# A change to a kernel

A Trainium2 kernel in Tile. Each change is traced through the code before it is run; then its result is given, and at the end why.

## The inputs

From the reference program:

~~~python
D_MODEL = 1024
BATCH = 1
SEQ = 512
DEPTH = 2
EXPAND = 2
D_INNER = EXPAND * D_MODEL
CHUNK = 128
NORM_EPS = 1e-6
S5_WIDTH = D_INNER // 2
S5_GROUP = 16
S5_GROUPS = S5_WIDTH // S5_GROUP
S5_STATE = 64
SSD_WIDTH = D_INNER - S5_WIDTH
SSD_HEAD_DIM = 64
SSD_HEADS = SSD_WIDTH // SSD_HEAD_DIM
SSD_GROUPS = 2
SSD_REP = SSD_HEADS // SSD_GROUPS
SSD_STATE = 128
SSD_CONV = 4
SSD_CONV_DIM = SSD_WIDTH + 2 * SSD_GROUPS * SSD_STATE
AB_PROJ = D_INNER + S5_WIDTH + SSD_CONV_DIM + SSD_HEADS
RET_HEADS = 4
RET_QK_DIM = D_MODEL // RET_HEADS
RET_V_DIM = D_INNER // RET_HEADS
RET_PROJ = 2 * RET_HEADS * RET_QK_DIM + 2 * D_INNER
ROPE_BASE = 10000.0
N_EVEN = (DEPTH + 1) // 2
N_ODD = DEPTH // 2
kernel_name = 's5_ssd_retention_hybrid'
F32 = jnp.float32
_first_inputs = setup_inputs
_narrow_inputs = setup_inputs
~~~

The reference program's inputs, by name, type and shape:

~~~text
x: float32 [1, 512, 1024]
layer_norm_w: float32 [2, 1024]
ab_w_in: float32 [1, 1024, 4624]
s5_lam_re: float32 [1, 64, 64]
s5_lam_im: float32 [1, 64, 64]
s5_log_dt: float32 [1, 64]
s5_b_re: float32 [1, 64, 64, 16]
s5_b_im: float32 [1, 64, 64, 16]
s5_c_re: float32 [1, 64, 16, 64]
s5_c_im: float32 [1, 64, 16, 64]
s5_d: float32 [1, 1024]
s5_glu_w: float32 [1, 1024, 1024]
s5_glu_b: float32 [1, 1024]
ssd_conv_w: float32 [1, 4, 1536]
ssd_conv_b: float32 [1, 1536]
ssd_dt_bias: float32 [1, 16]
ssd_a_log: float32 [1, 16]
ssd_d: float32 [1, 16]
ssd_norm_w: float32 [1, 1024]
ab_w_out: float32 [1, 2048, 1024]
ret_w_in: float32 [1, 1024, 6144]
ret_gn_w: float32 [1, 2048]
ret_gn_b: float32 [1, 2048]
ret_w_out: float32 [1, 2048, 1024]
final_norm_w: float32 [1024]
~~~

## The kernel

This version passes the check below. Parts that the changes do not touch are left out, as marked.

~~~python
import math
from contextlib import ExitStack, contextmanager
import numpy as np
import concourse.bass as bass
import concourse.tile as tile
from concourse import mybir
from concourse.masks import make_identity
from concourse._compat import with_exitstack
F32 = mybir.dt.float32
F32R = mybir.dt.float32r
I32 = mybir.dt.int32
AF = mybir.ActivationFunctionType
ALU = mybir.AluOpType
P = 128
SEQ = 512
D = 1024
KD = D // P
EPS = 1e-6
NC4 = SEQ // P
T5 = 8
NK = SEQ // T5
BUFS = {'x': 16, 'v': 17, 'm': 20, 's': 4, 'p': 5, 'f': 8}
POOL_P = ((1, 1), (2, 1), (3, 1))
WARM = 11
SPLIT = [f"z{m}" for m in range(16)] + [f"u{m}" for m in range(2, 8)]
SILU_Z = tuple(range(8, 16))
GELU_P = ()
AX, AZ = 200, 600
KEEP = (2, 3)
POOL_Z = (7,)
VEC_X = ((0, 0), (1, 0), (0, 1), (1, 1))
ORDER = """x8 x10 d0 x9 x11 q0 x0 x1 x2 x3 e0 b0 x4 x5 x6 x7 w0 a0 s0 u2 u3 k0 b1 s1 z0 z1 a1 c0 s2 z2 z3 u4 u5 k1 b2
 s3 z4 z5 a2 c1 z6 z7 n0 n1 u6 u7 k2 b3 a3 c2 o0 o1 z8 z9 z10 z11 k3 o2 o3 c3 z12 z13 z14 z15 o4 o5 p0 p1 p2 p3 o6 o7 p4 p5 p6 p7"""
MAGIC = 12582912.0
LOG2E = 1.4426950408889634
LN2_HI = 0.693359375
LN2_LO = -2.12194440e-4
TWO_PI_1 = 6.28125
TWO_PI_2 = 0.0019350051879882812
TWO_PI_3 = 2.0 * math.pi - 6.28125 - 0.0019350051879882812
@with_exitstack
def trunk_kernel(ctx: ExitStack, tc: tile.TileContext, a: dict, out: bass.AP):
    nc = tc.nc
    vec, act, pool, pe, sp = nc.vector, nc.scalar, nc.gpsimd, nc.tensor, nc.sync
    cp = ctx.enter_context(tc.tile_pool(name="cp", bufs=1))
    wq = ctx.enter_context(tc.tile_pool(name="wq", bufs=2))
    hp = ctx.enter_context(tc.tile_pool(name="hp", bufs=1))
    wp = ctx.enter_context(tc.tile_pool(name="wp", bufs=2))
    tp = ctx.enter_context(tc.tile_pool(name="tp", bufs=1))
    sv = ctx.enter_context(tc.tile_pool(name="sv", bufs=1))
    sm = ctx.enter_context(tc.tile_pool(name="sm", bufs=1))
    pp = ctx.enter_context(tc.tile_pool(name="pp", bufs=4, space=bass.MemoryType.PSUM))
    dp = ctx.enter_context(tc.tile_pool(name="dp", bufs=1, space=bass.MemoryType.DRAM))
    def acc(name):
        return pp.tile([P, 512], F32, name=name, tag="acc", bufs=3)
    def aux(name, tag="a"):
        return pp.tile([P, 512], F32, name=name, tag=tag, bufs=2 if tag == "a" else 3)
    def const(name, shape, src=None):
        t = cp.tile(shape, F32, name=name)
        if src is not None:
            sp.dma_start(t, src)
        return t
    wcount = [0]
    wdma = {}
    def after(name):
        return tc.issue_after(wdma[name])
    @contextmanager
    def rank(v):
        old = tc.cur_priority
        tc.cur_priority = v
        yield
        tc.cur_priority = old
    def rank_w():
        wcount[0] += 1
        return rank(-2000000 + 20 * wcount[0])
    def rank_e():
        return rank(-1000000 + 20 * wcount[0])
    def ld_w(src, name, halves=1, ahead=0):
        raw = wp.tile([P, KD, P], F32, name=name + "w", tag="raw", bufs=3)
        with rank(tc.cur_priority - ahead):
            wdma[name] = sp.dma_start(raw, src).ins
        return split_w(raw, name, halves)
    def split_w(raw, name, halves=1):
        h = wq.tile([P, KD, P], F32R, name=name + "h", tag="wh", bufs=2)
        lo = wq.tile([P, KD, P], F32R, name=name + "l", tag="wl", bufs=2)
        n = KD // halves
        with rank_w():
            for k in range(0, KD, n):
                act.activation(h[:, k:k + n], raw[:, k:k + n], AF.Copy)
                vec.tensor_tensor(lo[:, k:k + n], raw[:, k:k + n], h[:, k:k + n].bitcast(F32), op=ALU.subtract)
        return h, lo
    def mm3(ps, w, xh, xl, ks=range(KD), start=True, stop=True):
        wh, wl = w
        ks = list(ks)
        for i, k in enumerate(ks):
            pe.matmul(ps, wh[:, k, :], xh[k], start=start and i == 0, stop=False)
            pe.matmul(ps, wh[:, k, :], xl[k], start=False, stop=False)
            pe.matmul(ps, wl[:, k, :], xh[k], start=False, stop=stop and i == len(ks) - 1)
    def split(src, th, tl):
        act.activation(th, src, AF.Copy)
        vec.tensor_tensor(tl, src, th.bitcast(F32), op=ALU.subtract)
    lnw = const("lnw", [P, 2, KD])
    ident = cp.tile([P, P], F32, name="ident")
    make_identity(nc, ident)
    ones = cp.tile([P, 1], F32, name="ones")
    vec.memset(ones, 1.0)
    def rsqrt_col(parts, n, name):
        r = sm.tile([P, 8], F32, name=name, tag="rs_col", bufs=2)
# ... lines 109 to 113 left out
        vec.tensor_scalar(y.bitcast(I32), ms.bitcast(I32), 1, None, op0=ALU.logical_shift_right)
        vec.tensor_scalar(ms8, ms, -1.0 / 8192, None, op0=ALU.mult)
        vec.tensor_scalar(y.bitcast(I32), y.bitcast(I32), -1.0, 1597463007.0, op0=ALU.mult, op1=ALU.add)
        vec.scalar_tensor_tensor(t, y, y, ms, op0=ALU.mult, op1=ALU.mult)
        vec.scalar_tensor_tensor(u, t, -3.0, y, op0=ALU.add, op1=ALU.mult)
        vec.scalar_tensor_tensor(t, u, u, ms, op0=ALU.mult, op1=ALU.mult)
        vec.scalar_tensor_tensor(y, t, -12.0, u, op0=ALU.add, op1=ALU.mult)
        vec.scalar_tensor_tensor(t, y, y, ms8, op0=ALU.mult, op1=ALU.mult)
        vec.scalar_tensor_tensor(u, t, 768.0 / 8192, y, op0=ALU.add, op1=ALU.mult)
        return u
    def rsqrt_small(y, ss, n, name, w=4):
        ms = sm.tile([P, w], F32, name=name + "ms", tag="rs_ms", bufs=2, padded_shape=[P, 4])
        vec.tensor_scalar(ms, ss, 1.0 / n, EPS, op0=ALU.mult, op1=ALU.add)
        yi = sm.tile([P, w], I32, name=name + "yi", tag="rs_yi", bufs=2, padded_shape=[P, 4])
        vec.tensor_scalar(yi, ms.bitcast(I32), 1, None, op0=ALU.logical_shift_right)
        vec.tensor_scalar(yi, yi, -1.0, 1597463007.0, op0=ALU.mult, op1=ALU.add)
        cur = yi.bitcast(F32)
        for it in range(3):
            t = sm.tile([P, w], F32, name=f"{name}t{it}", tag="rs_t", bufs=2, padded_shape=[P, 4])
# ... lines 133 to 136 left out
    def rstd(sqs, n, name, bc):
        ps = aux(name + "ps")
        for c in range(NC4):
            for i, s in enumerate(sqs):
                pe.matmul(ps[:, c:c + 1], s[:, c * P:(c + 1) * P], ones,
                          start=i == 0, stop=i == len(sqs) - 1)
        y = sm.tile([P, 4], F32, name=name + "y", tag="rs_y", bufs=4)
        rsqrt_small(y, ps[:, 0:4], n, name)
        pb = aux(name + "pb")
        for c in range(NC4):
            pe.transpose(pb[:, c * P:(c + 1) * P], y[:, c:c + 1].broadcast_to([P, P]), ident)
        act.activation(bc, pb, AF.Copy)
        return y
    def t(tag, name, dt=F32, n=SEQ):
        return (hp if tag in ("x", "m") else tp).tile([P, n], dt, name=name, tag=tag, bufs=BUFS[tag], padded_shape=[P, SEQ + 4 if tag == "p" else SEQ])
    def f(name, shape, dt=F32):
        return tp.tile(shape, dt, name=name, tag="f", bufs=BUFS["f"])
    def big(name, shape):
        return tp.tile(shape, F32, name=name, tag="big", bufs=1)
    hT = []
    def layer0():
        sq = []
        xn = [t("v" if k == KD - 1 else "x", f"xn{k}") for k in range(KD)]
        xs = [t("m", f"x{k}") for k in range(KD)]
        xh, xl = [], []
        wr = [0]
        def ld_raw(src, name, ahead=0):
            tag = ("raw", "wh", "wl")[wr[0] % 3]
            wr[0] += 1
            raw = (wp if tag == "raw" else wq).tile([P, KD, P], F32, name=name + "w", tag=tag, bufs=3 if tag == "raw" else 2)
            wcount[0] += 1
            with rank(tc.cur_priority - ahead):
                wdma[name] = sp.dma_start(raw, src).ins
            return raw
        def mm1(ps, raw, x):
            for k in range(KD):
                pe.matmul(ps, raw[:, k, :], x[k], start=k == 0, stop=k == KD - 1)
        def proj(src, name, tag="acc", ahead=0):
            ps = acc(name) if tag == "acc" else aux(name, tag)
            if name in SPLIT:
                mm3(ps, ld_w(src, name, ahead=ahead), xh, xl)
            else:
                mm1(ps, ld_raw(src, name, ahead), xn)
            return ps
        warm = aux("warm", "b")
        with rank(-4000000):
            for i in range(WARM):
                pe.matmul(warm[:, 0:P], ones.broadcast_to([P, P]), ones.broadcast_to([P, P]), start=True, stop=True)
            act.activation(sv.tile([P, 1], F32, name="warm_act"), ones, AF.Copy)
        rbc = cp.tile([P, SEQ], F32, name="rbc0")
        with rank(-3000000):
            s5pr = t("m", "s5p", n=192).rearrange("p (i w) -> p i w", w=64)
            sp.dma_start(s5pr, a["s5p"])
            sp.dma_start(lnw, a["lnw"])
            w0 = []
            for k in range(KD):
                sp.dma_start(xs[k], a["xT"][k])
                if k == 0:
                    w0 += [ld_raw(a["w_u"][m], f"u{m}") for m in range(1)]
            w0 += [ld_raw(a["w_u"][m], f"u{m}") for m in range(1, 2)]
            for k in range(KD):
                q = t("p", f"xq{k}")
                act.activation(q, xs[k], AF.Square)
                act.activation(xs[k], xs[k], AF.Identity, scale=lnw[:, 0, k:k + 1])
                if k:
                    vec.tensor_tensor(sq[0], sq[0], q, op=ALU.add)
                sq.append(q)
            pu = [acc(f"u{m}") for m in range(2)]
            for k in range(KD):
                pe.matmul(pu[0], w0[0][:, k, :], xs[k], start=k == 0, stop=k == KD - 1)
            rstd(sq[:1], D, "rs0", rbc)
            mm1(pu[1], w0[1], xs)
            for k in range(KD):
                vec.tensor_tensor(xn[k], xs[k], rbc, op=ALU.mult)
        tri = const("tri", [P, P], a["tri"])
        hpar = const("hpar", [P, 2, 16], a["hpar"])
        cvw = const("cvw", [P, 12, 5], a["cvw"])
        chp = const("chp", [P, 4, KD], a["chp"])
        s5 = {}
        u_d = dp.tile([T5, D, NK], F32, name="u_d")
        def parts(_):
            for k in range(KD):
                h, lo = t("x", f"xh{k}", F32R), t("x", f"xl{k}", F32R)
                split(xn[k], h, lo)
                xh.append(h), xl.append(lo)
        def s5_in(m):
            ps = proj(a["w_u"][m], f"u{m}") if m > 1 else pu[m]
            with rank_e():
                us = t("p", f"us{m}")
                ud, sd = us.rearrange("p (t k) -> p t k", t=T5), ps.rearrange("p (k t) -> p t k", t=T5)
                if m > 1:
                    act.activation(ud, sd, AF.Copy)
                else:
                    vec.tensor_tensor(ud, sd, rbc.rearrange("p (k t) -> p t k", t=T5), op=ALU.mult)
                sp.dma_start(u_d[:, m * P:(m + 1) * P, :].rearrange("t c k -> c t k"),
                             us.rearrange("p (t k) -> p t k", t=T5))
        def s5_begin(_):
            s5.update(s5_params(s5pr))
            s5_setup(s5)
        s5_in(0)
        s5_in(1)
        sA = [P, NC4, 16]
        dtn = sv.tile(sA, F32, name="dtn")
        dda = sv.tile(sA, F32, name="dda")
        def steps(_):
            ps_dt = acc("dt")
            raw = wp.tile([P, KD, 16], F32, name="dtw", tag="raw", bufs=3, padded_shape=[P, KD, P])
            sp.dma_start(raw, a["w_dt"])
            for k in range(KD):
                pe.matmul(ps_dt[0:16], raw[:, k], xn[k], start=k == 0, stop=k == KD - 1)
            vT = t("s", "vT")[0:16]
            dtt = t("s", "dtt")[:, 0:384].rearrange("p (i c h) -> p i c h", i=6, c=NC4)
            with rank_e():
                act.activation(vT, ps_dt[0:16], AF.Copy)
            ps_v = aux("ps_v")
            for c in range(NC4):
                pe.transpose(ps_v[:, c * 16:(c + 1) * 16], vT[:, c * P:(c + 1) * P], ident[0:16, 0:16])
            v = dtt[:, 0]
            vec.tensor_tensor(v, ps_v[:, 0:64].rearrange("p (c i) -> p c i", c=NC4),
                              hpar[:, 0, :].unsqueeze(1).broadcast_to(sA), op=ALU.add)
            e = dtt[:, 1]
            vec.scalar_tensor_tensor(e, v, -1.0, v, op0=ALU.mult, op1=ALU.max)
            act.activation(e, e, AF.Exp, scale=-1.0)
            ea = sv.tile([P, 16], F32, name="ea")
# ... lines 261 to 273 left out
            vec.scalar_tensor_tensor(dtn, q, 2.0, v, op0=ALU.mult, op1=ALU.add)
            vec.scalar_tensor_tensor(dda, dtn, -1.0, ea.unsqueeze(1).broadcast_to(sA), op0=ALU.mult, op1=ALU.mult)
        nacs = sv.tile(sA, F32, name="nacs")
        dcd = sv.tile([P, 3, NC4, 16], F32, name="dcd")
        ds, cd, ec = dcd[:, 0], dcd[:, 1], dcd[:, 2]
        at_d = dp.tile([NC4, 16, P], F32, name="at_d")
        def decay(_):
            ps_a = aux("ps_a")
            pe.matmul(ps_a[:, 0:64], tri, dda.rearrange("p c h -> p (c h)"), start=True, stop=True)
            pe.matmul(ps_a[:, 64:128], ones.broadcast_to([P, P]), dda.rearrange("p c h -> p (c h)"), start=True, stop=True)
            vec.tensor_scalar(nacs.rearrange("p c h -> p (c h)"), ps_a[:, 0:64], -1.0, None, op0=ALU.mult)
            vec.tensor_tensor(ds.rearrange("p c h -> p (c h)"), ps_a[:, 64:128], nacs.rearrange("p c h -> p (c h)"), op=ALU.add)
            vec.tensor_copy(cd.rearrange("p c h -> p (c h)"), ps_a[:, 64:128])
            vec.tensor_copy(ec.rearrange("p c h -> p (c h)"), ps_a[:, 0:64])
            dcf = dcd.rearrange("p i c h -> p (i c h)")
            act.activation(dcf, dcf, AF.Exp)
            vec.tensor_tensor(ds, ds, dtn, op=ALU.mult)
            ps_at = aux("ps_at")
            for c in range(NC4):
                pe.matmul(ps_at[0:16, c * P:(c + 1) * P], dda[:, c, :], tri, start=True, stop=True)
            aT = t("s", "aT")[0:16].rearrange("p (c l) -> p c l", c=NC4)
            vec.tensor_copy(aT.rearrange("p c l -> p (c l)"), ps_at[0:16])
            sp.dma_start(at_d.rearrange("c h l -> h c l"), aT)
        xbc = [None] * 12
        def conv(m):
            ps = proj(a["w_xbc"][m], f"xbc{m}", ahead=AX)
            g = t("v", f"cva{m}")
            with rank_e():
                act.activation(g, ps, AF.Identity, scale=cvw[:, m, 3:4], bias=cvw[:, m, 4:5])
                for j in range(2, -1, -1):
                    d = 3 - j
                    vec.scalar_tensor_tensor(g[:, d:], ps[:, 0:SEQ - d], cvw[:, m, j:j + 1], g[:, d:],
                                             op0=ALU.mult, op1=ALU.add)
            act.activation(g, g, AF.Silu)
            xbc[m] = g
        prev = [None, None]
        def ssd(c):
            yb, bT, cT = xbc[0:8], xbc[8:10], xbc[10:12]
            cs = slice(c * P, (c + 1) * P)
            ps_cb = aux(f"cb{c}", "b")
            for gr in range(2):
                pe.matmul(ps_cb[:, gr * P:(gr + 1) * P], bT[gr][:, cs], cT[gr][:, cs], start=True, stop=True)
            cbn = t("s", f"cbn{c}").rearrange("p (i g l) -> p i g l", i=2, g=2)
            cbm, bn = cbn[:, 0], cbn[:, 1]
            vec.tensor_tensor(cbm, ps_cb[:, 0:256].rearrange("p (g l) -> p g l", g=2),
                              tri.unsqueeze(1).broadcast_to([P, 2, P]), op=ALU.mult)
            if c < NC4 - 1:
                ps_b = aux(f"pb{c}", "b")
                for gr in range(2):
                    pe.transpose(ps_b[:, gr * P:(gr + 1) * P], bT[gr][:, cs], ident)
                act.activation(bn.rearrange("p g l -> p (g l)"), ps_b[:, 0:256], AF.Copy)
            for gr in range(2):
                hs = slice(8 * gr, 8 * gr + 8)
                xdt = t("v", f"xdt{c}{gr}").rearrange("p (h d) -> p h d", d=64)
                ps_x = aux(f"px{c}{gr}", "b")
                for i in range(4):
                    pe.transpose(ps_x[:, i * P:(i + 1) * P], xbc[4 * gr + i][:, cs], ident)
                vec.tensor_tensor(xdt, ps_x.rearrange("p (h d) -> p h d", d=64),
                                  dtn[:, c, hs].unsqueeze(2).broadcast_to([P, 8, 64]), op=ALU.mult)
                if c < NC4 - 1:
                    xds = t("v", f"xds{c}{gr}")
                    vec.tensor_tensor(xds.rearrange("p (h d) -> p h d", d=64), ps_x.rearrange("p (h d) -> p h d", d=64),
                                      ds[:, c, hs].unsqueeze(2).broadcast_to([P, 8, 64]), op=ALU.mult)
                    ps_s = aux(f"st{c}{gr}", "b")
                    pe.matmul(ps_s, bn[:, gr, :], xds, start=True, stop=True)
                if c > 0:
                    ps_o = aux(f"yo{c}{gr}", "b")
                    pe.matmul(ps_o, cT[gr][:, cs], prev[gr], start=True, stop=True)
                    yo = t("v", f"yos{c}{gr}")
                    vec.tensor_tensor(yo.rearrange("p (h d) -> p h d", d=64), ps_o.rearrange("p (h d) -> p h d", d=64),
                                      ec[:, c, hs].unsqueeze(2).broadcast_to([P, 8, 64]), op=ALU.mult)
                dec = tp.tile([P, 8, P], F32, name=f"dec{c}{gr}", tag="g", bufs=3)
                sp.dma_start(dec, at_d[c, hs, :].partition_broadcast(P))
                for i in range(8):
                    act.activation(dec[:, i, :], dec[:, i, :], AF.Abs, bias=nacs[:, c, 8 * gr + i:8 * gr + i + 1])
                act.activation(dec, dec, AF.Exp, scale=-1.0)
                vec.tensor_tensor(dec, dec, cbm[:, gr, :].unsqueeze(1).broadcast_to([P, 8, P]), op=ALU.mult)
                ps_y = aux(f"y{c}{gr}", "b")
                for pr in range(4):
                    if c > 0:
                        pe.matmul(ps_y[:, pr * P:(pr + 1) * P], yo[:, pr * P:(pr + 1) * P], ident, start=True, stop=False)
                    for hh in range(2):
                        i = 2 * pr + hh
                        pe.matmul(ps_y[64 * hh:64 * hh + 64, pr * P:(pr + 1) * P], xdt[:, i, :], dec[:, i, :],
                                  start=c == 0, stop=True)
                for pr in range(4):
                    m = 4 * gr + pr
                    vec.scalar_tensor_tensor(yb[m][:, cs], xbc[m][:, cs], chp[:, 0, m:m + 1],
                                             ps_y[:, pr * P:(pr + 1) * P], op0=ALU.mult, op1=ALU.add)
                if c == 0:
                    prev[gr] = t("s", f"prev{gr}")
                    act.activation(prev[gr], ps_s, AF.Copy)
                elif c < NC4 - 1:
                    h_ = prev[gr].rearrange("p (h d) -> p h d", d=64)
                    vec.tensor_tensor(h_, h_, cd[:, c, hs].unsqueeze(2).broadcast_to([P, 8, 64]), op=ALU.mult)
                    vec.tensor_tensor(prev[gr], prev[gr], ps_s, op=ALU.add)
        z_d = dp.tile([16, P, SEQ], F32, name="z_d")
        def gate_in(m):
            ps = proj(a["w_za" if m >= 8 else "w_zb"][m % 8], f"z{m}", ahead=AZ)
            with rank_e():
                zt = t("p", f"z{m}s")
                act.activation(zt, ps, AF.Silu if m in SILU_Z else AF.Copy)
                sp.dma_start(z_d[m], zt)
        y5h, y5l, za = [None] * 8, [None] * 8, [None] * 8
        ybh, ybl = [None] * 8, [None] * 8
        def glu_in(m):
            if za[m - m % 2] is None:
                zp = f(f"za{m}r", [P, 2, SEQ])
                za[m - m % 2:m - m % 2 + 2] = [zp[:, 0], zp[:, 1]]
            zt = za[m]
            sp.dma_start(zt, z_d[8 + m])
            y = s5["y"].get(m)
            if y is None:
                y = t("m", f"y5{m}r")
                sp.dma_start(y, s5["y_d"][m])
            h, lo = t("m", f"y5h{m}", F32R), t("m", f"y5l{m}", F32R)
            if 8 + m not in SILU_Z:
                act.activation(zt, zt, AF.Silu)
            if m // 2 in GELU_P:
                act.activation(y, y, AF.Gelu_apprx_tanh)
            (pool if m in POOL_Z else vec).tensor_tensor(zt, zt, y, op=ALU.mult)
            split(y, h, lo)
            y5h[m], y5l[m] = h, lo
        def ssd_norm(gr):
            yb = xbc[0:8]
            sqs = []
            for i in range(4):
                m = 4 * gr + i
                zt = t("p", f"zb{m}r")
                sp.dma_start(zt, z_d[m])
                if m not in SILU_Z:
                    act.activation(zt, zt, AF.Silu)
                pool.tensor_tensor(yb[m], yb[m], zt, op=ALU.mult)
                act.activation(zt, yb[m], AF.Square)
                if i:
                    pool.tensor_tensor(sqs[0], sqs[0], zt, op=ALU.add)
                sqs.append(zt)
            rg = t("m", f"rg{gr}")
            rstd(sqs[:1], 512, f"rsg{gr}", rg)
            for i in range(4):
                m = 4 * gr + i
                vec.scalar_tensor_tensor(yb[m], yb[m], chp[:, 1, m:m + 1], rg, op0=ALU.mult, op1=ALU.mult)
                h, lo = t("v", f"ybh{m}", F32R), t("s" if m == 7 else "v", f"ybl{m}", F32R)
                split(yb[m], h, lo)
                ybh[m], ybl[m] = h, lo
        h_d = dp.tile([KD, P, SEQ], F32, name="h_d")
        def out_b(m):
            ps = acc(f"ob{m}")
            mm3(ps, ld_w(a["w_o0"][m, 1], f"ob{m}"), ybh, ybl)
            with rank_e():
                x = t("p", f"hb{m}")
                with after(f"ob{m}"):
                    sp.dma_start(x, a["xT"][m])
                vec.tensor_tensor(x, ps, x, op=ALU.add)
                sp.dma_start(h_d[m], x)
        stage = dict(a=lambda j: s5_state(s5, u_d, j), b=lambda j: s5_kern(s5, j), c=lambda j: s5_out(s5, j),
                     k=lambda j: s5_taps(s5, j), d=steps, e=decay, q=s5_begin, w=parts, u=s5_in,
                     s=ssd, x=conv, z=gate_in, p=glu_in, n=ssd_norm, o=out_b)
        for o in ORDER.split():
            stage[o[0]](int(o[1:]))
        yah, yal = [], []
        for m in range(8):
            ps = acc(f"gl{m}")
            mm3(ps, ld_w(a["w_glu"][m], f"gl{m}"), y5h, y5l)
            with rank_e():
                sg = t("p", f"sg{m}")
                act.activation(sg, ps, AF.Sigmoid, bias=chp[:, 3, m:m + 1])
                vec.tensor_tensor(sg, sg, za[m], op=ALU.mult)
                h, lo = t("x", f"yah{m}", F32R), t("x", f"yal{m}", F32R)
                split(sg, h, lo)
            yah.append(h), yal.append(lo)
        for m in range(KD):
            ps = acc(f"oa{m}")
            mm3(ps, ld_w(a["w_o0"][m, 0], f"oa{m}"), yah, yal)
            with rank_e():
# ... lines 449 to 453 left out
                vec.tensor_tensor(x, ps, x, op=ALU.add)
                hT.append(x)
    def cmul(eng, o, x, y, shape, name, conj_tmp):
        (orr, oi), (xr, xi), (yr, yi) = o, x, y
        t1, t2 = conj_tmp
        eng.tensor_tensor(t1, xr, yr, op=ALU.mult)
        eng.tensor_tensor(t2, xi, yi, op=ALU.mult)
        eng.tensor_tensor(orr, t1, t2, op=ALU.subtract)
        eng.tensor_tensor(t1, xr, yi, op=ALU.mult)
        eng.tensor_tensor(t2, xi, yr, op=ALU.mult)
        eng.tensor_tensor(oi, t1, t2, op=ALU.add)
    def s5_params(pr):
        W = 64
# ... lines 467 to 469 left out
        def s():
            cnt[0] += 1
            return scr[(cnt[0] - 1) // 8][:, (cnt[0] - 1) % 8]
# ... lines 473 to 491 left out
        vec.tensor_tensor(dt, em, sf, op=ALU.add)
# ... lines 493 to 496 left out
        vec.tensor_tensor(xa, lr, dt, op=ALU.mult)
        sf, em = exp_parts(xa)
        mag = s()
        vec.tensor_tensor(mag, em, sf, op=ALU.add)
# ... lines 501 to 503 left out
        vec.tensor_tensor(th, li, dt, op=ALU.mult)
        n = s()
        vec.tensor_scalar(n, th, 0.5 / math.pi, MAGIC, op0=ALU.mult, op1=ALU.add)
        vec.tensor_scalar(n, n, MAGIC, None, op0=ALU.subtract)
# ... lines 508 to 514 left out
        vec.tensor_tensor(zz, hh, hh, op=ALU.mult)
# ... lines 516 to 520 left out
        vec.scalar_tensor_tensor(qq, qq, 1.0, hh, op0=ALU.add, op1=ALU.mult)
# ... lines 522 to 528 left out
        vec.tensor_tensor(nr, cm_, mag, op=ALU.mult)
        vec.tensor_tensor(nr, nr, em1, op=ALU.add)
        vec.tensor_scalar(pw[:, 0, 0, :], nr, 1.0, None, op0=ALU.add)
        den, t1, t2 = s(), s(), s()
        vec.tensor_tensor(den, lr, lr, op=ALU.mult)
        vec.tensor_tensor(t1, li, li, op=ALU.mult)
        vec.tensor_tensor(den, den, t1, op=ALU.add)
# ... lines 536 to 539 left out
        vec.tensor_tensor(t1, nr, lr, op=ALU.mult)
        vec.tensor_tensor(t2, ai, li, op=ALU.mult)
        vec.tensor_tensor(t1, t1, t2, op=ALU.subtract)
        vec.tensor_tensor(cf[:, 0, :], t1, den, op=ALU.mult)
        vec.tensor_tensor(t1, ai, lr, op=ALU.mult)
        vec.tensor_tensor(t2, nr, li, op=ALU.mult)
        vec.tensor_tensor(t1, t1, t2, op=ALU.add)
# ... lines 547 to 556 left out
        al = f("s5al", [P, 8, 2, 32])
# ... lines 558 to 562 left out
        pws = sv.tile([P, 2, 8, 2, 32], F32, name="s5pws")
        pool.memset(pws[:, :, 0, 0, :], 1.0)
        pool.memset(pws[:, :, 0, 1, :], 0.0)
        for par in range(2):
# ... lines 567 to 570 left out
        al_d = dp.tile([8, 2, 64, 2, 32], F32, name="al_d")
# ... lines 572 to 574 left out
        m8 = sv.tile([P, 32], F32, name="s5m8")
        vec.tensor_tensor(m8, mag[:, 0:32], mag[:, 0:32], op=ALU.mult)
        for _ in range(2):
            vec.tensor_tensor(m8, m8, m8, op=ALU.mult)
        rot = big("rot", [P, 2, 32, NK])
        pool.memset(rot[:, 0, :, 0:1], 1.0)
        pool.memset(rot[:, 1, :, 0:1], 0.0)
        h32 = [P, 32]
        scr4 = scr4[:, 0:192].rearrange("p (i w) -> p i w", w=32)
# ... lines 584 to 586 left out
        def square():
            vec.tensor_tensor(w1, ca, ca, op=ALU.mult)
            vec.tensor_tensor(w2, sa, sa, op=ALU.mult)
            vec.scalar_tensor_tensor(sb_, ca, 2.0, sa, op0=ALU.mult, op1=ALU.mult)
            vec.tensor_tensor(cb_, w1, w2, op=ALU.subtract)
            vec.tensor_tensor(w1, cb_, cb_, op=ALU.mult)
            vec.tensor_tensor(w2, sb_, sb_, op=ALU.mult)
            vec.tensor_tensor(w1, w1, w2, op=ALU.add)
            vec.tensor_scalar(w1, w1, -0.5, 1.5, op0=ALU.mult, op1=ALU.add)
            vec.tensor_tensor(ca, cb_, w1, op=ALU.mult)
            vec.tensor_tensor(sa, sb_, w1, op=ALU.mult)
# ... lines 598 to 602 left out
        while n < NK:
            lv = lvs[:, n.bit_length() - 1]
            vec.tensor_copy(lv[:, 0], ca)
            vec.tensor_copy(lv[:, 1], sa)
            for k0 in range(0, n, 16):
                nn = min(16, n - k0)
                sh = [P, 32, nn]
                cc, cs_ = (lv[:, i].unsqueeze(2).broadcast_to(sh) for i in range(2))
                xr, xi = (rot[:, i, :, k0:k0 + nn] for i in range(2))
                yr, yi = (rot[:, i, :, n + k0:n + k0 + nn] for i in range(2))
                cmul(pool, (yr, yi), (xr, xi), (cc, cs_), sh, "rot", (rt[:, 0, :, 0:nn], rt[:, 1, :, 0:nn]))
            n *= 2
            if n < NK:
                square()
        return dict(pws=pws, al_d=al_d, cf=cf, m8=m8, rot=rot)
    def s5_setup(s5):
        kd = dp.tile([4, P, 2, 256], F32, name="kd")
        zt = f("s5z", [P, 2, P])
        pool.memset(zt, 0.0)
        for j in range(4):
            sp.dma_start(kd[j, :, :, 0:P], zt)
        cf = s5["cf"]
        sH = [P, 16, 16]
        bAh, bd = [], []
        for ci in range(2):
            x = t("m", f"s5bA{ci}").rearrange("p (g c) -> p g c", c=16)
            sp.dma_start(x, a["s5bA"][:, ci])
            bAh.append(x)
        cm = t("m", "s5cm").rearrange("p (i g c) -> p i g c", i=2, c=16)
        for gh in range(2):
            gl = slice(16 * gh, 16 * gh + 16)
            c0 = cf[:, 0, gl].unsqueeze(2).broadcast_to(sH)
            c1 = cf[:, 1, gl].unsqueeze(2).broadcast_to(sH)
            d = [t("m", f"s5bd{gh}{par}").rearrange("p (g c) -> p g c", c=32) for par in range(2)]
            for par in range(2):
                pool.memset(d[par][:, :, 16 - 16 * par:32 - 16 * par], 0.0)
            for ci in range(2):
                pool.tensor_tensor(cm[:, 0], c0, bAh[ci][:, gl], op=ALU.mult)
                pool.tensor_tensor(cm[:, 1], c1, bAh[1 - ci][:, gl], op=ALU.mult)
                for par in range(2):
                    q = slice(64 * par, 64 * par + 64)
                    pool.tensor_tensor(d[par][64 * ci:64 * ci + 64, :, 16 * par:16 * par + 16], cm[q, ci], cm[q, 1 - ci],
                                       op=ALU.subtract if ci else ALU.add)
            bd.append(d)
        y_d = dp.tile([8, P, SEQ], F32, name="y_d")
        o_d = dp.tile([4, 4, P, SEQ], F32, name="o_d")
        eye, dK = const("eye", [P, 16], a["eye"]), const("dK", [P, 8], a["dK"])
        s5.update(eye=eye, dK=dK, kd=kd, bd=bd, y_d=y_d, o_d=o_d, X={}, U={}, y={}, os={})
    def s5_state(s5, u_d, j):
        rot = s5["rot"]
        U = f(f"U{j}", [P, 16, NK])
        for tt in range(T5):
            sp.dma_start(U[16 * tt:16 * tt + 16],
                         u_d[tt, 256 * j:256 * j + 256, :].rearrange("(g c) k -> c g k", c=16))
        pss = [aux(f"S{j}{c}") for c in range(2)]
        for par in range(2):
            g0 = 16 * j + 8 * par
            al, b, tm = (f(f"{n}{j}{par}", [P, 2, 8, 2, 32]) for n in ("al", "b", "tm"))
            for tt in range(T5):
                src = s5["al_d"][T5 - 1 - tt, :, g0:g0 + 8].rearrange("c g h f -> c (g h f)")
                sp.dma_start(al[16 * tt:16 * tt + 16].rearrange("p c g h f -> p c (g h f)"),
                             src.partition_broadcast(16))
            sp.dma_start(b, a["s5bP"][j, par])
            eng = pool if (j, par) in POOL_P else vec
            for c in range(2):
                eng.tensor_tensor(tm[:, c], al[:, c], b[:, c], op=ALU.mult)
            eng.tensor_tensor(tm[:, 0], tm[:, 0], tm[:, 1], op=ALU.add)
            for c in range(2):
                eng.tensor_tensor(al[:, c], al[:, c], b[:, 1 - c], op=ALU.mult)
            eng.tensor_tensor(al[:, 1], al[:, 1], al[:, 0], op=ALU.subtract)
            for c, Pt in enumerate((tm[:, 0], al[:, 1])):
                for i in range(8):
                    pe.matmul(pss[c][64 * par:64 * par + 64, i * NK:(i + 1) * NK],
                              Pt[:, i].rearrange("p h f -> p (h f)"), U[:, 8 * par + i, :],
                              start=True, stop=True)
        g8 = slice(8 * j, 8 * j + 8)
        mg = t("m", f"mg{j}").rearrange("p (g k) -> p g k", k=NK)
        act.activation(mg, s5["m8"][:, g8].unsqueeze(2).broadcast_to([P, 8, NK]), AF.Copy)
        vec.memset(mg[:, :, 0:1], 0.0)
        gi, gt = ([t("m", f"{n}{j}{c}").rearrange("p (g k) -> p g k", k=NK) for c in range(2)]
                  for n in ("gi", "X"))
        for c in range(2):
            sc = pss[c].rearrange("p (g k) -> p g k", k=NK)[:, :, 0:NK - 1]
            vec.memset(gi[c][:, :, 0:1], 0.0)
            vec.tensor_tensor(gi[c][:, :, 1:], sc, rot[:, 0, g8, 1:], op=ALU.mult)
            vec.tensor_tensor(gt[1 - c][:, :, 1:], sc, rot[:, 1, g8, 1:], op=ALU.mult)
        for c, op in enumerate((ALU.add, ALU.subtract)):
            vec.tensor_tensor(gi[c][:, :, 1:], gi[c][:, :, 1:], gt[c][:, :, 1:], op=op)
        for c in range(2):
            vec.tensor_tensor_scan(gt[c].rearrange("p g k -> p (g k)"), mg.rearrange("p g k -> p (g k)"),
                                   gi[c].rearrange("p g k -> p (g k)"), 0.0, op0=ALU.mult, op1=ALU.add)
        for c in range(2):
            vec.tensor_tensor(gi[c], gt[1 - c], rot[:, 1, g8], op=ALU.mult)
        for c in range(2):
            vec.tensor_tensor(gt[c], gt[c], rot[:, 0, g8], op=ALU.mult)
        X = (gt[0], mg)
        for par, c in ((0, 0), (1, 0), (0, 1), (1, 1)):
            q = slice(64 * par, 64 * par + 64)
            eng = vec if (par, c) in VEC_X else pool
            eng.tensor_tensor(X[par][64 * c:64 * c + 64], gt[c][q], gi[c][q], op=ALU.add if c else ALU.subtract)
        s5["X"][j], s5["U"][j] = X, U
    def s5_kern(s5, j):
        pws, kd, bd = (s5[k] for k in ("pws", "kd", "bd"))
        sh = [P, 4, T5, 16]
        s5["os"][j] = []
        o_d = s5["o_d"]
        ct = t("m", f"ct{j}").rearrange("p (i r g c) -> p i r g c", i=2, r=2, c=16)
        sp.dma_start(ct, a["s5c"][j])
        for hf in range(2):
            gs = slice(8 * j + 4 * hf, 8 * j + 4 * hf + 4)
            os = []
            for par in range(2):
                o, tm = t("m", f"O{j}{hf}{par}"), t("m", f"ot{j}{hf}{par}")
                for c, x in enumerate((o, tm)):
                    pool.tensor_tensor(x.rearrange("p (g k c) -> p g k c", g=4, c=16),
                                       ct[:, c, par, 4 * hf:4 * hf + 4].unsqueeze(2).broadcast_to(sh),
                                       pws[:, par, :, c, gs].rearrange("p k g -> p g k").unsqueeze(3).broadcast_to(sh),
                                       op=ALU.mult)
                pool.tensor_tensor(o, o, tm, op=ALU.add)
                sp.dma_start(o_d[j, 2 * hf + par], o)
                os.append(o.rearrange("p (g l) -> p g l", g=4))
            s5["os"][j].append(os)
    def s5_taps(s5, j):
        kd, bd = s5["kd"], s5["bd"]
        ps_k = aux(f"K{j}")
        for hf, os in enumerate(s5["os"][j]):
            for i in range(4):
                gp = 8 * j + 4 * hf + i
                for par in range(2):
                    pe.matmul(ps_k[32 * i:32 * i + 32, hf * P:(hf + 1) * P], bd[gp // 16][par][:, gp % 16, :],
                              os[par][:, i], start=par == 0, stop=par == 1)
        ks = t("m", f"ks{j}", n=2 * P).rearrange("p (g l) -> p g l", g=2)
        act.activation(ks.rearrange("p g l -> p (g l)"), ps_k[:, 0:256], AF.Copy)
        for hf in range(2):
            vec.scalar_tensor_tensor(ks[:, hf, 0:16], s5["eye"], s5["dK"][:, 2 * j + hf:2 * j + hf + 1],
                                     ks[:, hf, 0:16], op0=ALU.mult, op1=ALU.add)
        sp.dma_start(kd[j, :, :, P:], ks)
    def s5_out(s5, j):
        kd, y_d, X, U = s5["kd"], s5["y_d"], s5["X"][j], s5["U"][j]
        O = []
        for qt in range(4):
            o = t("m", f"Or{j}{qt}")
            sp.dma_start(o, s5["o_d"][j, qt])
            O.append(o.rearrange("p (g l) -> p g l", g=4))
        Tp = []
        for hf in range(2):
            x = f(f"T{j}{hf}", [P, 8, P])
            for tt in range(T5):
                src = kd[j, :, hf, P - 16 * tt:2 * P - 16 * tt].rearrange("(q c) l -> c q l", c=16)
                sp.dma_start(x[16 * tt:16 * tt + 16], src)
            Tp.append(x)
        ysb = [t("m", f"ysb{j}{th}").rearrange("p (t i c) -> p t i c", t=4, c=16) for th in range(2)]
        for hf in range(2):
            ps_y = aux(f"Y{j}{hf}")
            for i in range(4):
                for par in range(2):
                    q = slice(64 * par, 64 * par + 64)
                    dst = ps_y[q, i * P:(i + 1) * P]
                    pe.matmul(dst, X[par][:, 4 * hf + i, :], O[2 * hf + par][:, i], start=True, stop=False)
                    pe.matmul(dst, U[:, 8 * par + 4 * hf + i, :], Tp[hf][:, 2 * i + par, :],
                              start=False, stop=True)
            for th in range(2):
                act.activation(ysb[th][:, :, 4 * hf:4 * hf + 4, :],
                               ps_y.rearrange("p (i t c) -> p t i c", i=4, t=T5)[:, 4 * th:4 * th + 4], AF.Copy)
        y = [t("m", f"y5{j}{par}") for par in range(2)]
        for th in range(2):
            ps_t = aux(f"Yt{j}{th}")
            for i in range(4):
                pe.transpose(ps_t[:, i * P:(i + 1) * P], ysb[th][:, i].rearrange("p i c -> p (i c)"), ident)
            for par in range(2):
                act.activation(y[par].rearrange("p (k t) -> p t k", t=T5)[:, 4 * th:4 * th + 4, :],
                               ps_t.rearrange("p (t r k) -> p t r k", t=4, r=2)[:, :, par, :],
                               AF.Copy if j in GELU_P else AF.Gelu_apprx_tanh)
        for par in range(2):
            if j in KEEP:
                s5["y"][2 * j + par] = y[par]
            else:
                sp.dma_start(y_d[2 * j + par], y[par])
    def layer1():
# ... lines 782 to 787 left out
        hh, hl, sq = [], [], []
# ... lines 789 to 798 left out
        rnat = cp.tile([P, 4], F32, name="rnat")
        y_ = rstd(sq[:1], D, "rs1", rbc)
        vec.tensor_copy(rnat, y_)
        vec.tensor_tensor(cosT, cosT, rbc, op=ALU.mult)
        vec.tensor_tensor(sinT, sinT, rbc, op=ALU.mult)
        def proj(src, name, tag="acc"):
            ps = acc(name) if tag == "acc" else aux(name, tag)
            mm3(ps, ld_w(src, name), hh, hl)
            return ps
        def rot(h, which):
            pe_, po_ = (proj(a["w_qk"][h, which, i], f"qk{h}{which}{i}", "b" if h == 0 and which else "acc")
                        for i in range(2))
# ... lines 811 to 820 left out
            return r
        def mmx(ps, x, y, xs, ys, start, stop):
            if ys.stop - ys.start > P:
                prs = ((x[0], y[0]), (x[0], y[1]), (x[1], y[0]))
            else:
                prs = ((x[2], y[2]),)
            for i, (p, q) in enumerate(prs):
                pe.matmul(ps, p[:, xs], q[:, ys], start=start and i == 0, stop=stop and i == len(prs) - 1)
        def qkv(h):
# ... lines 830 to 843 left out
            for c in range(NC4):
                x = t("v", f"v{h}{c}s")
                mu = sm.tile([P, 1], F32, name=f"mu{h}{c}", tag="mu", bufs=4)
# ... lines 847 to 903 left out
        o0 = qkv(0)
        o1 = qkv(1)
        g0 = gate(0, o0)
        g1 = gate(1, o1)
# ... lines 908 to 913 left out
        o2 = qkv(2)
        o3 = qkv(3)
# ... lines 916 to 923 left out
        g2 = gate(2, o2)
# ... lines 925 to 927 left out
        g3 = gate(3, o3)
        yh, yl = g2[0] + g3[0], g2[1] + g3[1]
        ss = sv.tile([P, NC4, 4], F32, name="ss")
        def fold(c, i, ps, cols, part):
            x = fin[c][i][:, cols]
            vec.tensor_tensor(x, x, ps, op=ALU.add)
            sq = t("p", f"fq{c}{part}")
            act.activation(sq[:, cols], x, AF.Square, accum_out=ss[:, c, part:part + 1])
# ... lines 936 to 950 left out
        for kq in range(4):
            raw = wp.tile([P, 2, 512], F32, name=f"om{kq}w", tag="raw", bufs=3)
# ... lines 953 to 976 left out
def _tiles(w, kt, mt):
    k, m = w.shape
    return np.ascontiguousarray(w.reshape(kt, P, mt, P).transpose(2, 1, 0, 3))
def _layout(i):
# ... lines 981 to 987 left out
    r["w_u"] = _tiles(w[:, 2048:3072], KD, 8)
# ... lines 989 to 997 left out
    par = np.stack([x(i["s5_lam_re"])[0], x(i["s5_lam_im"])[0],
                    np.broadcast_to(x(i["s5_log_dt"])[0][:, None], (64, 64))])
# ... lines 1000 to 1009 left out
    r["eye"] = np.tile(np.eye(16, dtype=np.float32), (8, 1))
# ... lines 1011 to 1026 left out
    dec = np.stack([np.where(dd >= 0, (1.0 - 2.0 ** (-5.0 - h)) ** np.maximum(dd, 0) / 16.0, 0.0)
                          for h in range(4)])
    r["tab"] = np.concatenate([np.cos(th)[None], np.sin(th)[None], dec]).transpose(1, 0, 2)
    return {k: np.ascontiguousarray(v, dtype=np.float32) for k, v in r.items()}
def _build(arrays):
    import concourse.bacc as bacc
    nc = bacc.Bacc("TRN2", target_bir_lowering=False, num_devices=1, dynamic_dma_scratch_size=1024)
    aps = {k: nc.dram_tensor(f"in_{k}_dram", v.shape, F32, kind="ExternalInput").ap() for k, v in arrays.items()}
    out = nc.dram_tensor("out_0_dram", (SEQ, D), F32, kind="ExternalOutput").ap()
    with tile.TileContext(nc, schedule_with_timeline_sim=True) as tc:
        trunk_kernel(tc, aps, out)
    return nc
def kernel(**inputs):
    from concourse.bass_utils import run_bass_kernel_spmd
    arrays = _layout(inputs)
    nc = _build(arrays)
    r = run_bass_kernel_spmd(nc, [{f"in_{k}_dram": v for k, v in arrays.items()}], core_ids=[0])
    return r.results[0]["out_0_dram"].reshape(1, SEQ, D)
~~~

## The check

Each version is built for the chip and then run in the instruction-level simulator with its race detector on. The run must end, and the outputs must be finite and agree with the reference within bounds. A version can fail by a data race, a semaphore race, a deadlock, NaN or inf, wrong values, a read of memory that it has not written, or a refusal by the build. The simulator fills memory that was never written with NaN and refuses most reads of bytes that still belong to an earlier tile. Tile gives a tile its slot at its first write; tiles of one tag take their slots in the order in which the code first writes them, while other ready work may be reordered; a deadlock over slots is found when the kernel is built. The race detector takes semaphore waits and drains, with what follows from them, as order. Queue order serves between TensorE's matmuls and transposes, except in the row-tile case below; on another engine it does not order a compute instruction's write after an earlier compute instruction's read, whatever the distance. It also counts as data races, when nothing orders them, two engines on one PSUM bank and 32-partition quadrant, reads included; two matmuls from different row tiles of one tiling mode into one bank and quadrant; and two Pool instructions in which different Q7 cores both read or both write the same 16 partitions, the cores being counted from each operand's start partition. A wait on an engine's compute instruction covers its earlier compute instructions. Most reads of SBUF or PSUM bytes last written under another tensor's name are refused, padding included.

## Change 1, to the kernel above

~~~diff
--- before.py
+++ after.py
@@ -22,15 +22,16 @@
 BUFS = {'x': 16, 'v': 17, 'm': 20, 's': 4, 'p': 5, 'f': 8}
 POOL_P = ((1, 1), (2, 1), (3, 1))
 WARM = 11
-SPLIT = [f"z{m}" for m in range(16)] + [f"u{m}" for m in range(2, 8)]
+SPLIT = [f"z{m}" for m in range(16)] + [f"u{m}" for m in range(3, 8)]
 SILU_Z = tuple(range(8, 16))
 GELU_P = ()
 AX, AZ = 200, 600
 KEEP = (2, 3)
 POOL_Z = (7,)
 VEC_X = ((0, 0), (1, 0), (0, 1), (1, 1))
-ORDER = """x8 x10 d0 x9 x11 q0 x0 x1 x2 x3 e0 b0 x4 x5 x6 x7 w0 a0 s0 u2 u3 k0 b1 s1 z0 z1 a1 c0 s2 z2 z3 u4 u5 k1 b2
- s3 z4 z5 a2 c1 z6 z7 n0 n1 u6 u7 k2 b3 a3 c2 o0 o1 z8 z9 z10 z11 k3 o2 o3 c3 z12 z13 z14 z15 o4 o5 p0 p1 p2 p3 o6 o7 p4 p5 p6 p7"""
+ORDER = """x8 x10 d0 x9 x11 q0 x0 b0 x1 x2 g0 x3 e0 x4 k0 x5 b1 x6 a0 x7 w0 g1 s0 u3 t0 s1 z0 a1 k1 b2 z1 t1 s2 u4 c0 u5
+ t2 g2 s3 z2 a2 k2 b3 z3 t3 u6 c1 u7 z4 g3 z5 n0 z6 a3 z7 c2 n1 z8 k3 r0 z9 z10 r1 c3 z11 o0 p0 p1 o1 z12 p2 z13 p3 o2 z14
+ p4 p5 z15 o3 p6 p7 o4 o5 o6 o7"""
 MAGIC = 12582912.0
 LOG2E = 1.4426950408889634
 LN2_HI = 0.693359375
@@ -193,7 +194,7 @@
                 sp.dma_start(xs[k], a["xT"][k])
                 if k == 0:
                     w0 += [ld_raw(a["w_u"][m], f"u{m}") for m in range(1)]
-            w0 += [ld_raw(a["w_u"][m], f"u{m}") for m in range(1, 2)]
+            w0 += [ld_raw(a["w_u"][m], f"u{m}") for m in range(1, 3)]
             for k in range(KD):
                 q = t("p", f"xq{k}")
                 act.activation(q, xs[k], AF.Square)
@@ -201,11 +202,12 @@
                 if k:
                     vec.tensor_tensor(sq[0], sq[0], q, op=ALU.add)
                 sq.append(q)
-            pu = [acc(f"u{m}") for m in range(2)]
+            pu = [acc(f"u{m}") if m < 2 else aux(f"u{m}", "b") for m in range(3)]
             for k in range(KD):
                 pe.matmul(pu[0], w0[0][:, k, :], xs[k], start=k == 0, stop=k == KD - 1)
             rstd(sq[:1], D, "rs0", rbc)
             mm1(pu[1], w0[1], xs)
+            mm1(pu[2], w0[2], xs)
             for k in range(KD):
                 vec.tensor_tensor(xn[k], xs[k], rbc, op=ALU.mult)
         tri = const("tri", [P, P], a["tri"])
@@ -220,11 +222,11 @@
                 split(xn[k], h, lo)
                 xh.append(h), xl.append(lo)
         def s5_in(m):
-            ps = proj(a["w_u"][m], f"u{m}") if m > 1 else pu[m]
+            ps = proj(a["w_u"][m], f"u{m}") if m > 2 else pu[m]
             with rank_e():
                 us = t("p", f"us{m}")
                 ud, sd = us.rearrange("p (t k) -> p t k", t=T5), ps.rearrange("p (k t) -> p t k", t=T5)
-                if m > 1:
+                if m > 2:
                     act.activation(ud, sd, AF.Copy)
                 else:
                     vec.tensor_tensor(ud, sd, rbc.rearrange("p (k t) -> p t k", t=T5), op=ALU.mult)
@@ -233,8 +235,8 @@
         def s5_begin(_):
             s5.update(s5_params(s5pr))
             s5_setup(s5)
-        s5_in(0)
-        s5_in(1)
+        for m in range(3):
+            s5_in(m)
         sA = [P, NC4, 16]
         dtn = sv.tile(sA, F32, name="dtn")
         dda = sv.tile(sA, F32, name="dda")
@@ -307,6 +309,7 @@
             act.activation(g, g, AF.Silu)
             xbc[m] = g
         prev = [None, None]
+        held = {}
         def ssd(c):
             yb, bT, cT = xbc[0:8], xbc[8:10], xbc[10:12]
             cs = slice(c * P, (c + 1) * P)
@@ -348,6 +351,18 @@
                     act.activation(dec[:, i, :], dec[:, i, :], AF.Abs, bias=nacs[:, c, 8 * gr + i:8 * gr + i + 1])
                 act.activation(dec, dec, AF.Exp, scale=-1.0)
                 vec.tensor_tensor(dec, dec, cbm[:, gr, :].unsqueeze(1).broadcast_to([P, 8, P]), op=ALU.mult)
+                held[c, gr] = xdt, dec, yo if c > 0 else None
+                if c == 0:
+                    prev[gr] = t("s", f"prev{gr}")
+                    act.activation(prev[gr], ps_s, AF.Copy)
+                elif c < NC4 - 1:
+                    h_ = prev[gr].rearrange("p (h d) -> p h d", d=64)
+                    vec.tensor_tensor(h_, h_, cd[:, c, hs].unsqueeze(2).broadcast_to([P, 8, 64]), op=ALU.mult)
+                    vec.tensor_tensor(prev[gr], prev[gr], ps_s, op=ALU.add)
+        def ssd_y(c):
+            yb, cs = xbc[0:8], slice(c * P, (c + 1) * P)
+            for gr in range(2):
+                xdt, dec, yo = held[c, gr]
                 ps_y = aux(f"y{c}{gr}", "b")
                 for pr in range(4):
                     if c > 0:
@@ -360,13 +375,6 @@
                     m = 4 * gr + pr
                     vec.scalar_tensor_tensor(yb[m][:, cs], xbc[m][:, cs], chp[:, 0, m:m + 1],
                                              ps_y[:, pr * P:(pr + 1) * P], op0=ALU.mult, op1=ALU.add)
-                if c == 0:
-                    prev[gr] = t("s", f"prev{gr}")
-                    act.activation(prev[gr], ps_s, AF.Copy)
-                elif c < NC4 - 1:
-                    h_ = prev[gr].rearrange("p (h d) -> p h d", d=64)
-                    vec.tensor_tensor(h_, h_, cd[:, c, hs].unsqueeze(2).broadcast_to([P, 8, 64]), op=ALU.mult)
-                    vec.tensor_tensor(prev[gr], prev[gr], ps_s, op=ALU.add)
         z_d = dp.tile([16, P, SEQ], F32, name="z_d")
         def gate_in(m):
             ps = proj(a["w_za" if m >= 8 else "w_zb"][m % 8], f"z{m}", ahead=AZ)
@@ -408,6 +416,9 @@
                 if i:
                     pool.tensor_tensor(sqs[0], sqs[0], zt, op=ALU.add)
                 sqs.append(zt)
+            held["sq", gr] = sqs
+        def ssd_parts(gr):
+            yb, sqs = xbc[0:8], held["sq", gr]
             rg = t("m", f"rg{gr}")
             rstd(sqs[:1], 512, f"rsg{gr}", rg)
             for i in range(4):
@@ -426,7 +437,7 @@
                     sp.dma_start(x, a["xT"][m])
                 vec.tensor_tensor(x, ps, x, op=ALU.add)
                 sp.dma_start(h_d[m], x)
-        stage = dict(a=lambda j: s5_state(s5, u_d, j), b=lambda j: s5_kern(s5, j), c=lambda j: s5_out(s5, j),
+        stage = dict(g=lambda j: s5_state(s5, u_d, j), a=lambda j: s5_scan(s5, j), t=ssd_y, r=ssd_parts, b=lambda j: s5_kern(s5, j), c=lambda j: s5_out(s5, j),
                      k=lambda j: s5_taps(s5, j), d=steps, e=decay, q=s5_begin, w=parts, u=s5_in,
                      s=ssd, x=conv, z=gate_in, p=glu_in, n=ssd_norm, o=out_b)
         for o in ORDER.split():
@@ -647,14 +658,13 @@
         y_d = dp.tile([8, P, SEQ], F32, name="y_d")
         o_d = dp.tile([4, 4, P, SEQ], F32, name="o_d")
         eye, dK = const("eye", [P, 16], a["eye"]), const("dK", [P, 8], a["dK"])
-        s5.update(eye=eye, dK=dK, kd=kd, bd=bd, y_d=y_d, o_d=o_d, X={}, U={}, y={}, os={})
+        s5.update(eye=eye, dK=dK, kd=kd, bd=bd, y_d=y_d, o_d=o_d, X={}, U={}, y={}, os={}, P={})
     def s5_state(s5, u_d, j):
-        rot = s5["rot"]
         U = f(f"U{j}", [P, 16, NK])
         for tt in range(T5):
             sp.dma_start(U[16 * tt:16 * tt + 16],
                          u_d[tt, 256 * j:256 * j + 256, :].rearrange("(g c) k -> c g k", c=16))
-        pss = [aux(f"S{j}{c}") for c in range(2)]
+        s5["U"][j], s5["P"][j] = U, []
         for par in range(2):
             g0 = 16 * j + 8 * par
             al, b, tm = (f(f"{n}{j}{par}", [P, 2, 8, 2, 32]) for n in ("al", "b", "tm"))
@@ -670,7 +680,12 @@
             for c in range(2):
                 eng.tensor_tensor(al[:, c], al[:, c], b[:, 1 - c], op=ALU.mult)
             eng.tensor_tensor(al[:, 1], al[:, 1], al[:, 0], op=ALU.subtract)
-            for c, Pt in enumerate((tm[:, 0], al[:, 1])):
+            s5["P"][j].append((tm[:, 0], al[:, 1]))
+    def s5_scan(s5, j):
+        rot, U = s5["rot"], s5["U"][j]
+        pss = [aux(f"S{j}{c}") for c in range(2)]
+        for par in range(2):
+            for c, Pt in enumerate(s5["P"][j][par]):
                 for i in range(8):
                     pe.matmul(pss[c][64 * par:64 * par + 64, i * NK:(i + 1) * NK],
                               Pt[:, i].rearrange("p h f -> p (h f)"), U[:, 8 * par + i, :],
@@ -700,7 +715,7 @@
             q = slice(64 * par, 64 * par + 64)
             eng = vec if (par, c) in VEC_X else pool
             eng.tensor_tensor(X[par][64 * c:64 * c + 64], gt[c][q], gi[c][q], op=ALU.add if c else ALU.subtract)
-        s5["X"][j], s5["U"][j] = X, U
+        s5["X"][j] = X
     def s5_kern(s5, j):
         pws, kd, bd = (s5[k] for k in ("pws", "kd", "bd"))
         sh = [P, 4, T5, 16]
~~~

### Trace

1. The hunks in order.
- `SPLIT` drops u2.
- `ORDER` is rewritten, with new letters g, t and r.
- `w0` loads three weights (tags raw, wh, wl).
- `pu[2]` is `aux("u2","b")`, with `mm1(pu[2], w0[2], xs)`.
- `s5_in` takes the `pu` path for m = 0..2, and three calls precede ORDER.
- `held` is added. `ssd` is cut into `ssd` (xdt, dec, yo, prev) and `ssd_y` (ps_y, yb).
- `ssd_norm` is cut into squares and `ssd_parts`.
- The stage table gains g, a = `s5_scan`, t and r.
- `s5_state` keeps the U load and the al/b/tm products. `s5_scan` takes the matmuls and the scan, with P passed through `s5["P"]`.

2. u2. `pu[2]` is made from raw `xs`, without the norm factor. In `s5_in`, `if m > 2` sends m = 2 to `vec.tensor_tensor(ud, sd, rbc..., op=ALU.mult)`, which applies the factor as it does for u0 and u1. The weights are in wl slot 0, whose tile has the full `[P, KD, P]` F32 shape. The PSUM tile is the second of tag b, after `warm`, and b has three slots. Its values and space hold.

3. x tag (16 slots). xn0..xn6 hold 7. `w0` (parts) writes 16 more, so xl4 needs xn0 released. Readers of xn are the `mm1` projections x0..x11 and d0, and then the split. In the new ORDER x7 stands before w0, d0 is early, and every remaining u and z projection is in `SPLIT`, so it uses xh/xl. No later reader holds an xn, so this closes.

4. v tag (17 slots). After w0, xn7 is gone and 12 conv tiles remain.
- s0 adds xdt00, xds00, xdt01, xds01, which makes 16.
- s1 comes after t0, which frees both xdt. It adds xdt10 (13), xds10 (14), yos10 (15), xdt11 (16) and xds11 (17). yos11 needs an eighteenth place, and xds10 was last read by the `ps_s` matmul of gr 0, earlier in the code. It fits.
- s2 is the same after t1, and s3 is smaller.
- In r0, cva8..11 are free after s3, leaving 8 yb + 8 = 16. r1 gains the four yb that r0 finished.

No slot waits on later code.

5. g, s, b and p tags.
- dec: s(c) makes two and t(c) frees both before s(c+1), so at most 2 of 3.
- s: prev0, prev1 and one cbn, so 3 of 4.
- b: `ps_s`, `ps_o` and `ps_x` are at most three, and `ps_y` is now written when no `ps_s` is live.
- p: n0 keeps zb0r until r0 and n1 keeps zb4r until r1. That leaves three slots for z8, z9 and z10.

These close by count.

6. m tag (20 slots). bd holds 4 until k3. At c0 the live tiles are bd 4, X0 2, X1 2 and the O tiles of b2 4, together 12. c0 then writes Or 4, ysb 2 and y5 2, which reaches 20 at most. c1 is bd 4 + X1, X2 4 + O3 4 + 8 = 20. c2 is bd 4 + X2, X3 4 + O3 4 + 8 = 20. In c3, bd and O3 are gone, and two kept y of c2 are present. In the p stages, four kept y and 16 splits reach at most 20, with kept y freed as p4..p7 run. There is no slot cycle.

7. f tag (8 slots). g0 holds U0 and six tiles. a0 reads P0 before g1. At g1: U0 + U1 + six = 8. c0 precedes g2, so U1 + U2 + six = 8. c1 precedes g3, so U2 + U3 + six = 8. T tiles are made in c after the matching a freed al and tm. It fits.

8. The ssd split. `prev` for c = 1 is changed after `ps_o` read it, in the same stage. `ssd_y(c)` writes only columns `cs` of xbc, which `ssd(c)` has already transposed, and s(c+1) reads other columns. bT and cT are tiles 8..11, untouched by yb. The values hold.

9. z_d readers. n0 needs z0..z3, and z3 is before it. n1 needs z4..z7, and z7 is before it. p3 needs z11, p5 needs z13 and p7 needs z15, all earlier. r0 and r1 precede o0. c3 precedes p6. All are written first.

10. u_d readers. `s5_state(j)` runs `sp.dma_start(U[16 * tt:16 * tt + 16], u_d[tt, 256 * j:256 * j + 256, :]...)`. The writer is `s5_in(m)`: `sp.dma_start(u_d[:, m * P:(m + 1) * P, :]...)`. So g(j) needs u(2j) and u(2j+1).
- g0 reads rows 0..255, which are u0 and u1, written before ORDER begins.
- g1 reads rows 256..511, which are u2 (256..383) and u3 (384..511). u2 is written before ORDER. ORDER has `x7 w0 g1 s0 u3 t0`, so u3 comes two stages after g1.
- g2 follows `u4 c0 u5 t2`, so rows 512..767 are there.
- g3 follows `u6 c1 u7 z4`, so rows 768..1023 are there.

Only g1 is out of place.

11. Could the order be mended on the machine? The load of U1 is traced before the write of u3. Tile records read-then-write on those bytes, so the u3 write waits for the load instead of feeding it. Is there another writer of rows 384..511? `u_d` is one DRAM tile `[T5, D, NK]`, and only `s5_in` writes it; m = 0, 1, 2 cover rows 0..383. Is the load perhaps in `s5_scan`? The diff leaves the U lines in `s5_state`, and `s5_scan` takes `U = s5["U"][j]`. So a1, although it stands after u3, multiplies the U1 that g1 loaded. All eight loads of `U1` in g1 read 128 unwritten rows, whatever the schedule.

12. What shows. Bytes of u_d that nothing has written are read: partition groups of U1, columns 8..15 (par 1). Unwritten memory is filled with NaN, so U1 would also carry NaN into the matmuls of a1 and c1. The read itself comes first. It is ordered, so no race is involved, and the slot counts above give no build cycle ahead of it.

13. Forecast. The version should fail at g1, where U1 reads rows 384..511 of `u_d` before u3 has written them. This is certain on every schedule; NaN would only follow from it. The rest of the change closes on the printed lines. The left-out lines of `s5_params` and `steps` do not bear on the finding.

Verdict before the run: it reads memory that it has not written, or goes out of bounds (chance of passing: 3 in 100).

### Result

The version produced NaN or inf.

~~~text
NonfiniteError: u_d_240 has 8192 nan elements, 50%
~~~

## Trying a fix

Step 10 found it. In u_d_240, the suffixed `u_d`, one `U1` load covers 256 rows of 64, or 16384 elements. The missing `u3` rows make 128 × 64 = 8192, the reported 50%. `u3` must precede `g1`; `w0` already supplies its only inputs.

~~~diff
--- before.py
+++ after.py
@@ -30,5 +30,5 @@
 POOL_Z = (7,)
 VEC_X = ((0, 0), (1, 0), (0, 1), (1, 1))
-ORDER = """x8 x10 d0 x9 x11 q0 x0 b0 x1 x2 g0 x3 e0 x4 k0 x5 b1 x6 a0 x7 w0 g1 s0 u3 t0 s1 z0 a1 k1 b2 z1 t1 s2 u4 c0 u5
+ORDER = """x8 x10 d0 x9 x11 q0 x0 b0 x1 x2 g0 x3 e0 x4 k0 x5 b1 x6 a0 x7 w0 u3 g1 s0 t0 s1 z0 a1 k1 b2 z1 t1 s2 u4 c0 u5
  t2 g2 s3 z2 a2 k2 b3 z3 t3 u6 c1 u7 z4 g3 z5 n0 z6 a3 z7 c2 n1 z8 k3 r0 z9 z10 r1 c3 z11 o0 p0 p1 o1 z12 p2 z13 p3 o2 z14
  p4 p5 z15 o3 p6 p7 o4 o5 o6 o7"""
~~~

With `u3` between `w0` and `g1`, rows 384..511 are written before the eight loads of `U1`, which then wait for that DMA. The move adds no tile; `us3` takes one passing p slot, and the weight tags keep their per-stage use. The m, f and v counts stay at most 20, 8 and 17. The remaining risk is a slot cycle made by the move, or a race that the NaN stop hid, perhaps through left-out lines. Chance of passing: 88 in 100.

The patched version passed the check.

The run confirms that the build, race detector and values accept `w0 u3 g1 s0`; it was not run on a chip. The patch cures the fault and gives up `u3`'s planned place in the trace, behind the products of `g1` and behind `s0`. Moving `g1` to just after `u3` would put the load behind the write too; that order was not run. "its only inputs" is false: u3 also reads its weights, `a["w_u"][3]`. The pass does not prove each moved stage alone.

## Why change 1 failed

The rule that decides is that Tile takes its dependencies from the order in which the code is traced: a reader traced before its writer is not made to wait for it. In the passing original, the load was part of `a1`, traced after `u2 u3`. A chip would be harmed too: by the code, U1's columns 8..15 would take whatever DRAM held, and a1 and c1 would compute from it.

The trace in hindsight. The forecast was right about the cause, though not about the reported form. Step 10 decided it. False in step 13: "NaN would only follow from it"; the unwritten rows held NaN already, and the check reported them as NaN in `u_d_240`. The verdict's kind of failure was wrong for the same reason.

False in step 5: "That leaves three slots for z8, z9 and z10"; three holds for z8, but r0 precedes z9 and z10 and frees zb0r, leaving four. False in step 6: "bd holds 4 until k3"; `bd[gp // 16]` with `gp = 8 * j + 4 * hf + i` reads the first two tiles only for j = 0 and 1, so k1 frees them, c0 starts from 10 and not 12, and c0, c1 and c2 reach at most 18 and not 20. The conclusion that the slots suffice stands.

The patched version moves only u3 and passes, so the slot doubts of steps 3 to 7 have no failure there. The finding rested on no left-out lines.

To carry over. When a stage that reads a DRAM scratch tile is moved earlier in a traced order, or a stage that writes one is moved later, list the rows that are read and confirm that every write whose values the reader needs is traced before it.
